# A change to a kernel

A Trainium2 kernel in raw Bass for eight cores. Each change is traced through the code before it is run; then its result is given, and at the end why.

## The inputs

From the reference program:

~~~python
D_MODEL = 2048
BATCH = 8
SEQ = 2048
DEPTH = 2
DEC_BATCH = 8
DEC_SEQ = 16
PAST_LEN = 2048
CHUNK = 64
EPS = 1e-6
A_WIDTH = 1024
A_GROUPS = 4
A_GROUP_DIM = A_WIDTH // A_GROUPS
A_CHUNK = 128
B_HEADS = 16
B_Q_RANK = 512
B_KV_RANK = 512
B_NOPE = 128
B_ROPE = 64
B_VDIM = 128
B_QK = B_NOPE + B_ROPE
B_WIDTH = B_HEADS * B_VDIM
ATTN_SCALE = B_QK ** -0.5
ROPE_BASE = 10000.0
Q_BLOCK = 128
C_WIDTH = 1024
C_CONV = 3
N_BRANCH = 3
IN_SIZES = (A_WIDTH, A_WIDTH, A_WIDTH,
            B_Q_RANK, B_KV_RANK, B_ROPE, B_WIDTH,
            C_WIDTH, C_WIDTH, C_WIDTH, C_WIDTH,
            N_BRANCH * D_MODEL)
IN_SPLITS = tuple(sum(IN_SIZES[:i + 1]) for i in range(len(IN_SIZES) - 1))
N_IN = sum(IN_SIZES)
kernel_name = 'hybrid_chunk_streaming_encoder_step'
def setup_inputs(seed: int = 0) -> dict:
    key = jax.random.key(seed)
    ks = jax.random.split(key, 24)
    def nrm(k, shape, scale):
        return jax.random.normal(k, shape, jnp.float32) * scale
    def gain(k, shape):
        return 1.0 + 0.05 * jax.random.normal(k, shape, jnp.float32)
    return {
        'x_prompt': nrm(ks[0], (BATCH, SEQ, D_MODEL), 1.0),
        'x_sample': nrm(ks[1], (DEC_BATCH, DEC_SEQ, D_MODEL), 1.0),
        'cache_ckv': nrm(ks[2], (DEPTH, DEC_BATCH, PAST_LEN, B_KV_RANK), 1.0),
        'cache_kpe': nrm(ks[3], (DEPTH, DEC_BATCH, PAST_LEN, B_ROPE), 1.0),
        'state_conv': nrm(ks[4], (DEPTH, DEC_BATCH, C_CONV - 1, C_WIDTH), 1.0),
        'norm_gain': gain(ks[5], (DEPTH, D_MODEL)),
        'w_in': nrm(ks[6], (DEPTH, D_MODEL, N_IN), D_MODEL ** -0.5),
        'a_v_gain': gain(ks[7], (DEPTH, A_WIDTH)),
        'a_ws': nrm(ks[8], (DEPTH, A_GROUPS, A_CHUNK, A_CHUNK), A_CHUNK ** -0.5),
        'a_bias': 1.0 + 0.1 * jax.random.normal(ks[9], (DEPTH, A_GROUPS, A_CHUNK), jnp.float32),
        'b_q_gain': gain(ks[10], (DEPTH, B_Q_RANK)),
        'b_w_qb': nrm(ks[11], (DEPTH, B_Q_RANK, B_HEADS * B_QK), B_Q_RANK ** -0.5),
        'b_kv_gain': gain(ks[12], (DEPTH, B_KV_RANK)),
        'b_kr_gain': gain(ks[13], (DEPTH, B_ROPE)),
        'b_w_kvb': nrm(ks[14], (DEPTH, B_KV_RANK, B_HEADS * (B_NOPE + B_VDIM)), B_KV_RANK ** -0.5),
        'b_qn_gain': gain(ks[15], (DEPTH, B_NOPE)),
        'b_qr_gain': gain(ks[16], (DEPTH, B_ROPE)),
        'b_kn_gain': gain(ks[17], (DEPTH, B_NOPE)),
        'c_conv_w': nrm(ks[18], (DEPTH, C_CONV, C_WIDTH), C_CONV ** -0.5),
        'w_pa': nrm(ks[19], (DEPTH, A_WIDTH, D_MODEL), A_WIDTH ** -0.5),
        'w_pb': nrm(ks[20], (DEPTH, B_WIDTH, D_MODEL), B_WIDTH ** -0.5),
        'w_pc': nrm(ks[21], (DEPTH, C_WIDTH, D_MODEL), C_WIDTH ** -0.5),
        'w_out': nrm(ks[22], (DEPTH, D_MODEL, D_MODEL), D_MODEL ** -0.5),
    }
~~~

## The kernel

This version passes the check below. Parts that the changes do not touch are left out, as marked.

~~~python
import bisect
import collections
import numpy as np
import concourse.bass as bass
import concourse.mybir as mybir
from concourse.bass_utils import run_bass_kernel_spmd
F32 = mybir.dt.float32
BF16 = mybir.dt.bfloat16
AF = mybir.ActivationFunctionType
ALU = mybir.AluOpType
D = 2048
EPS = 1e-6
SCALE = 192 ** -0.5
TS = [1040, 1024]
CHS = [[(0, 352), (352, 344), (696, 344)], [(0, 512), (512, 512)]]
C_AU, C_AV, C_AZ, C_CQ, C_CKV, C_KPE, C_BZ = 0, 1024, 2048, 3072, 3584, 4096, 4160
C_CH, C_CB, C_CC, C_CZ, C_G = 6208, 7232, 8256, 9280, 10304
NSLOT = 8
# ... lines 19 to 30 stand in the diff
BIDX = {b: i for i, b in enumerate(BLOCKS)}
class Mem:
    def __init__(self, size):
        self.starts = [0]
        self.segs = {0: [size, None, {}]}
    def _cut(self, at):
        i = bisect.bisect_right(self.starts, at) - 1
        s = self.starts[i]
        if s == at:
# ... lines 40 to 58 left out
    def write(self, lo, hi, add, st):
        i, j = self.span(lo, hi)
        for s in self.starts[i:j]:
            seg = self.segs[s]
            if seg[1] is not None:
                add(seg[1], 'waw')
            for kv in seg[2].items():
                add(kv, 'war')
        for s in self.starts[i + 1:j]:
            del self.segs[s]
        del self.starts[i + 1:j]
        self.segs[lo] = [hi, st, {}]
# ... lines 71 to 82 left out
class Sched:
    def __init__(self, nc, base):
        self.nc = nc
        self.base = base
# ... lines 87 to 96 left out
        self.sb = Mem(1 << 18)
        self.psum = {}
# ... lines 99 to 105 left out
    def ready(self, reads, writes=()):
        t = 0.0
        for aps, write in ((reads, False), (writes, True)):
# ... lines 109 to 122 left out
    def ivals(self, ap):
        dt = mybir.dt.size(ap.dtype)
        dims = list(ap.ap)
        row = dims[0][0]
        off = ap.offset % row if row else ap.offset
        runs = [(off, off + 1)]
        for step, n in reversed(dims[1:]):
            if n == 1 or step == 0:
                continue
            if len(runs) == 1 and step <= runs[0][1] - runs[0][0]:
                runs = [(runs[0][0], runs[0][1] + step * (n - 1))]
            else:
                runs = [(a + step * k, b + step * k) for k in range(n) for a, b in runs]
        b0 = self.base[ap.tensor.name]
        return [(b0 + a * dt, b0 + b * dt) for a, b in runs]
    def deps(self, E, st, reads, writes, rk=(), wk=(), extra=()):
        need = {}
        def add(kv, kind):
            k, v = kv
            if (k == E and E == 'pe') or (k, v) == st:
# ... lines 143 to 148 stand in the diff
                    self.sb.read(lo, hi, add, st)
            elif ap.tensor.name.startswith('ps'):
                b = self.psum.setdefault(ap.tensor.name, [None, {}])
                if b[0]:
                    add(b[0], 'raw')
                for kv in b[1].items():
# ... lines 155 to 171 stand in the diff
                add(b[0], 'raw')
            b[1][st[0]] = max(b[1].get(st[0], 0), st[1])
        for k in wk:
            b = self.dram.setdefault(k, [None, {}])
            if b[0]:
                add(b[0], 'waw')
            for kv in b[1].items():
                add(kv, 'war')
            self.dram[k] = [st, {}]
        for kv in extra:
            add(kv, 'raw')
        at = 0.0
        for k, v in need.items():
            at = max(at, self.time((k, v)) + HOP)
# ... lines 186 to 190 left out
    def op(self, E, fn, reads, writes, inc=True, hold=0.3, lag=0.1, mode=None):
        st = (E, self.cnt[E] + 1)
        at = max(self.t[E], self.deps(E, st, reads, writes))
# ... lines 194 to 205 left out
    def dma(self, Q, out, in_, key, rk=(), wk=(), slow=False, us=None):
        if key not in self.dkeys:
# ... lines 208 to 212 left out
        st = (name, c + 16)
        at = self.deps(Q, st, [in_], [out], rk, wk, [(name, c)] if c else [])
# ... lines 215 to 221 left out
        self.E[Q].dma_start(out=out, in_=in_, **kw).then_inc(self.sem[name], 16)
    def finish(self, Q):
        for name, c in self.dcount.items():
            if self.waited[Q].get(name, 0) < c:
                self.waited[Q][name] = c
                self.E[Q].wait_ge(self.sem[name], c)
class Fifo:
    def __init__(self, tiles):
        self.free_ = collections.deque(tiles)
    def get(self):
        assert self.free_, 'pool is empty'
        return self.free_.popleft()
    def put(self, t):
        self.free_.append(t)
class Banks:
    def __init__(self, S, ps):
        self.S, self.ps = S, ps
# ... lines 239 to 242 left out
        return sorted(self.S.bank_ready(self.ps[b]) for b in self.free_)[n - 1] if n else 0.0
    def get(self):
        assert self.free_, 'no bank'
        b = min(self.free_, key=lambda b: (self.S.bank_ready(self.ps[b]), b))
        self.free_.remove(b)
        return b
    def put(self, b):
        self.free_.append(b)
class Want:
    def __init__(self, banks=0, reads=(), writes=(), pools=(), cond=None, after=None):
        self.banks, self.reads, self.writes, self.pools, self.cond, self.after = banks, reads, writes, pools, cond, after
class Layout:
    pass
def allocate(nc):
    L = Layout()
    L.base = {}
    end = nc.sbuf_usable_end
    start = (nc.sbuf_base + 31) // 32 * 32
    class Region:
        def __init__(self, lo, hi):
            self.at, self.hi = lo, hi
        def tile(self, name, shape, dt, at=None):
            n = mybir.dt.size(dt)
            for s in shape[1:]:
                n *= s
            off = self.at if at is None else at
            t = nc.alloc_sbuf_tensor_at(name, list(shape), dt, offset=off)
            L.base[t.name] = off
            if at is None:
                self.at = (off + n + 31) // 32 * 32
                assert self.at <= self.hi, (name, self.at, self.hi)
            return t
    A = Region(start, end)
    RB = 16 * 1040 * 2
    R0 = A.at
    L.R = [A.tile('R%d' % i, [128, 16, 1040], BF16) for i in range(3)]
    L.Rf = [A.tile('R%df' % i, [128, 8, 1040], F32, at=R0 + i * RB) for i in range(3)]
    L.yc = A.tile('yc', [128, 8, 1040], BF16)
# ... lines 281 to 287 stand in the diff
                            ('cst32', [128, 8, 2], F32), ('ngc', [128, 2, 16], F32), ('kvgc', [128, 2, 4], F32), ('qgc', [128, 2, 4], F32),
                            ('qngc', [128, 2], F32), ('kngc', [128, 2], F32), ('qrc', [128, 2, 2], F32), ('krc', [128, 2], F32),
# ... lines 290 to 295 stand in the diff
        out = {}
        for name, shape, dt in items:
            n = mybir.dt.size(dt)
            for s in shape[1:]:
                n *= s
            for r in regs:
                if r.at + n <= r.hi:
                    out[name] = r.tile(name, shape, dt)
                    break
            else:
                raise AssertionError(('no room', name, [r.hi - r.at for r in regs]))
        return out
    def setof(name, count, shape, dt):
        return [('%s%d' % (name, i), shape, dt) for i in range(count)]
    L.B = []
    L.S = []
    L.P3 = []
    for p in range(4):
        par, t0 = p % 2, p < 2
        items = [('tabC', [128, 1040], F32), ('tabS', [128, 1040], F32)] + setof('F', 6, [128, 512], F32) + [('tabK', [128, 1040], F32)]
# ... lines 316 to 330 left out
        if t0:
# ... lines 332 to 334 left out
            for r in region_set(par):
                at = r.at
                for lo, t in busy:
                    if r.at <= lo < r.hi:
                        regs.append(Region(at, lo))
# ... lines 340 to 342 left out
                        at = (lo + n + 31) // 32 * 32
                regs.append(Region(at, r.hi))
            items = [('ctm1', [128, 4, 512], BF16), ('cfm1', [128, 4, 512], BF16), ('kpc1', [128, 512], BF16)]
            items += [('qab', [128, 4, 256], BF16), ('ctxn', [128, 4, 256], BF16)] + setof('sqS', 3, [128, 512], F32) + setof('ssS', 3, [128, 16], F32)
            items += setof('tS', 2, [128, 256], F32) + setof('PS', 3, [128, 256], BF16) + [('ctn', [16, 512], BF16), ('rsS', [128, 256], F32)]
# ... lines 348 to 363 stand in the diff
    nc = bass.Bass("TRN2", target_bir_lowering=False, dynamic_dma_scratch_size=4096)
    def din(name, shape):
        return nc.dram_tensor(name, list(shape), F32, kind="ExternalInput").ap()
    def dout(name, shape):
        return nc.dram_tensor(name, list(shape), F32, kind="ExternalOutput").ap()
    xt = [din("x0", [16, 128, 1040]), din("x1", [16, 128, 1024])]
# ... lines 370 to 385 left out
    L = allocate(nc)
    ps = [nc.alloc_psum_tensor("ps%d" % i, [128, 512], F32) for i in range(8)]
    S = Sched(nc, L.base)
    def emit(plan):
# ... lines 390 to 392 left out
        def mm(out, lhsT, rhs, start, stop, inc=None, skip=False):
            n = 1
            for d in out.shape[1:]:
                n *= d
            mode = (1 if lhsT.shape[0] <= 64 else 0, 1 if out.shape[0] <= 64 else 0)
            hold = max(n / 2400, 0.11) * (4 if lhsT.dtype == F32 else 1)
            if mode[1] and not start and lhsT.shape[0] == 128:
                hold = 0.01
            S.op('pe', lambda e: e.matmul(out, lhsT=lhsT, rhs=rhs, start=start, stop=stop, skip_group_check=skip), [lhsT, rhs], [out],
                 stop if inc is None else inc, hold, 0.2, mode)
# ... lines 403 to 407 left out
        def act(out, in_, func, bias=None, scale=1.0, accum=None):
            kw = {}
            r = [in_]
            if bias is not None:
                kw['bias'] = bias
                r.append(bias)
            if not isinstance(scale, float):
                r.append(scale)
            if accum is not None:
                kw['accum_out'] = accum
            S.op('act', lambda e: e.activation(out=out, in_=in_, func=func, scale=scale, **kw), r, [out] + ([accum] if accum is not None else []),
                 hold=0.06 + size(in_) / 1200, lag=0.12)
        def tt(out, a, b, op, eng='dve'):
            S.op(eng, lambda e: e.tensor_tensor(out=out, in0=a, in1=b, op=op), [a, b], [out], hold=0.1 + size(a) / (960 if eng == 'dve' else 300), lag=0.06)
# ... lines 422 to 424 left out
        def ts(out, a, s1, s2, op0, op1, eng='dve'):
            S.op(eng, lambda e: e.tensor_scalar(out=out, in0=a, scalar1=s1, scalar2=s2, op0=op0, op1=op1),
                 [a] + [s for s in (s1, s2) if not isinstance(s, float)], [out], hold=0.16 + size(a) / 960, lag=0.06)
        def tsm(out, a, s, eng='dve'):
# ... lines 429 to 433 left out
        def cp(out, a, eng='dve'):
            S.op(eng, lambda e: e.tensor_copy(out=out, in_=a), [a], [out], hold=0.1 + size(a) / 960, lag=0.06)
        def memset(ap, v, eng='dve'):
            S.op(eng, lambda e: e.memset(ap, v), [], [ap])
        W = Layout()
        W.live = {}
        W.free = collections.deque(range(NSLOT))
        W.next = 0
        W.loaded = {}
        def w_issue():
            while plan is not None and W.free and W.next < len(plan):
                key = plan[W.next]
                W.next += 1
# ... lines 447 to 452 stand in the diff
                if key not in W.live:
                    W.live[key] = 0
                    order.append(key)
                return L.W[0]
            assert key in W.loaded, ('no slot for', key, W.loaded)
            return L.W[W.loaded[key]]
        def done(key):
            if plan is None:
                return
            W.free.append(W.loaded.pop(key))
            w_issue()
# ... lines 464 to 474 left out
        G = Banks(S, ps)
# ... lines 476 to 539 left out
        def group(out, K, lhs, rhs, step=True):
            for k in range(K):
                mm(out, lhs(k), rhs(k), k == 0, k == K - 1)
            if step:
                tick()
# ... lines 545 to 556 left out
        memset(L.mean64[0:64, 0:64], 1.0 / 64)
        memset(L.mean64[64:128, 64:128], 1.0 / 64)
        memset(L.mean64f[:, :], 1.0 / 64)
# ... lines 560 to 567 stand in the diff
        def xf(p):
            a = L.Rf[1 - p % 2]
# ... lines 570 to 583 stand in the diff
            xn = L.R[p % 2]
            b = G.get()
            mm(ps[b][:, 0:w], L.onesf[:, :], L.PN[p]['accx'][:, c0:c0 + w], True, True)
# ... lines 587 to 590 left out
            for k in range(16):
                stt(xn[:, k, c0:c0 + w], X(k)[:, c0:c0 + w], L.ngc[:, l, k:k + 1], r[:, 0:w], ALU.mult, ALU.mult)
# ... lines 593 to 598 left out
        def run_pass(p, ti, l, nxt):
            T = TS[ti]
            CH = CHS[ti]
            t0 = ti == 0
            xn = L.R[p % 2]
            hT = L.R[1 - p % 2]
            yb = L.R[2]
            yc, ya = L.yc, L.ya
# ... lines 607 to 609 left out
            B = L.B[p]
# ... lines 611 to 614 left out
            PD = [Fifo([B['Pd%d' % i]]) for i in range(4)]
            HL = Fifo([(B['hl0'], B['hl1'])])
            N = collections.Counter()
            def wb(b):
                return (l, p, b)
            def wv(b, n):
                return need(wb(b))[:, :].rearrange("p (k n) -> p k n", n=n)
            def xr_(c0, w):
                return lambda k: xn[:, k, c0:c0 + w]
# ... lines 624 to 629 stand in the diff
            if not t0:
                S.dma('sp', L.kp[0][0:64, 0:1024], kpsc[l], 'kp0', rk=[('kp', l)], us=4)
                S.dma('sp', L.kp[1][64:128, 0:1024], kpsc[l], 'kp1', rk=[('kp', l)], us=4)
            tsm(B['tabK'][:, 0:T], B['tabK'][:, 0:T], L.krc[:, l:l + 1])
            tsm(B['tabC'][:, 0:T], B['tabC'][:, 0:T], L.qrc[:, l, 0:1])
            tsm(B['tabS'][:, 0:T], B['tabS'][:, 0:T], L.qrc[:, l, 1:2])
            def latent(which, gain, dst, out):
                for ci, (c0, w) in enumerate(CH):
                    bs = []
                    for j in range(4):
# ... lines 640 to 646 left out
                        if j == 0:
                            acc = Fp.get()
# ... lines 649 to 654 left out
                    def fin(c0=c0, w=w, bs=bs, acc=acc):
# ... lines 656 to 661 left out
                        for j in range(4):
                            src = ps[bs[j]][:, 0:w]
# ... lines 664 to 932 left out
            def branch_c():
                for c in range(8):
# ... lines 935 to 971 left out
                    done(wb(('cb', c)))
            filler = (Stream(branch_c()), lambda: 24 * nc_ - N['c'] - (3 if N['s'] < 16 else 0))
            s1, s2, s3, s4 = Stream(p1()), Stream(pv()), Stream(att()), Stream(pre())
            run(lambda: [s1, s2, s4, s3] if N['pre'] * natt < (N['att'] + natt // 16) * npre else [s1, s2, s3, s4], filler, 10 if t0 else 0)
            if t0:
                s5 = Stream(sample_sweep(p, l, ckT, yb, wb, wv))
                run(lambda: [s5], filler)
# ... lines 979 to 1033 stand in the diff
                    else:
                        o = Q['avs%d' % (g % 2)]
                        stt(o[:, :], src, ss[0:m, s:s + 1], gn, ALU.mult, ALU.mult)
# ... lines 1037 to 1043 stand in the diff
                    b = G.get()
                    rb = L.biasr[:, g * 128:(g + 1) * 128].unsqueeze(1).to_broadcast([128, 4, 128])
                    mm(ps[b][:, :].rearrange("p (s t) -> p s t", t=128), L.ones[:, :], rb, True, False)
                    for i in range(4):
                        s = half * 4 + i
                        mm(ps[b][:, i * 128:(i + 1) * 128], vn[:, s, c * 128:(c + 1) * 128], L.wsmT[:, l, g, :], False, i == 3)
                    tick()
                    tt(ya[:, c, half * 512:half * 512 + 512], ps[b][:, :], ya[:, c, half * 512:half * 512 + 512], ALU.mult)
                    G.put(b)
                if t0:
                    b = G.get()
                    mm(ps[b][:, 0:16], L.ones[:, :], L.biasr[:, g * 128:g * 128 + 16], True, False)
# ... lines 1056 to 1154 stand in the diff
            Z = L.B[p] if i == 0 else L.S[p]
            S.dma('pool', Z['ctm%d' % i][:, :, :], ctm_d[l, :, c4 * 4:c4 * 4 + 4, :], 'ctm%d' % i)
            S.dma('pool', Z['cfm%d' % i][:, :, :], cfm_d[l, :, :, c4 * 512:c4 * 512 + 512], 'cfm%d' % i)
            S.dma('pool', Z['kpc%d' % i][0:64, :], kpc_d[l, :, c4 * 512:c4 * 512 + 512], 'kpc%d' % i)
        def sample_sweep(p, l, ckT, yb, wb, wv):
            B = L.B[p]
            Z = dict(L.S[p])
            for k in ('ctm0', 'cfm0', 'kpc0'):
                Z[k] = B[k]
# ... lines 1164 to 1195 left out
            def norms(i):
                m, cf, _, _ = tilev(i)
                ss = Z['ssS%d' % (i % 3)]
                for q in range(4):
# ... lines 1200 to 1206 left out
                    S.op('dve', lambda e: e.reduce_sum(out=ss[0:m, q * 4:q * 4 + 4], in_=s[0:m, :].rearrange("p (h d) -> p h d", d=128),
                                                       axis=mybir.AxisListType.X), [s[0:m, :]], [ss[0:m, q * 4:q * 4 + 4]], hold=0.65)
# ... lines 1209 to 1255 left out
            for h in range(16):
                v = wv(('vv', h // 4), 512)
                o = (h % 4) * 128
                for k in range(4):
                    mm(ps[b][:, h * 16:h * 16 + 16], v[:, k, o:o + 128], Z['ctxn'][:, k, h * 16:h * 16 + 16], h == 0 and k == 0, k == 3,
                       skip=True)
# ... lines 1262 to 1268 left out
        for c0, w in CHS[0]:
# ... lines 1270 to 1288 left out
    with nc.Block() as block:
        @block.sync
        def _(sync_eng):
# ... lines 1292 to 1295 left out
def _tables():
    half = 32
    inv = (np.float32(10000.0) ** (-np.arange(half, dtype=np.float32) / np.float32(half))).astype(np.float32)
    C = np.zeros((2, 128, 1040), np.float32)
    Sn = np.zeros((2, 128, 1040), np.float32)
    K = np.zeros((2, 128, 1040), np.float32)
    for t in range(2):
        pos = np.concatenate([t * 1024 + np.arange(1024), 2048 + np.arange(16)]).astype(np.float32)
        ang = (pos[:, None] * inv[None, :]).astype(np.float32)
        c, s = np.cos(ang).astype(np.float32).T, np.sin(ang).astype(np.float32).T
        c2, s2 = np.concatenate([c, c]), np.concatenate([-s, s])
        C[t] = np.concatenate([c2, c2])
        Sn[t] = np.concatenate([s2, s2])
        K[t] = np.concatenate([c2, s2])
    return C, Sn, K
def _pack(w_in, w_qb, w_kvb, w_pa, w_pb, w_pc, w_out):
    out = np.empty((2, len(BLOCKS), 128, 2048), np.float32)
# ... lines 1313 to 1319 stand in the diff
        for b in BLOCKS:
# ... lines 1321 to 1332 stand in the diff
                a, c = qb[:, 2 * j], qb[:, 2 * j + 1]
                w = np.concatenate([a[:, 0:128], c[:, 0:128], a[:, 128:192], c[:, 128:192], a[:, 160:192], a[:, 128:160], c[:, 160:192], c[:, 128:160]], axis=1)
# ... lines 1335 to 1345 stand in the diff
            elif k == 'kk':
                w = kvb[:, 4 * j:4 * j + 4, 0:128].reshape(512, 512)
            elif k == 'vv':
                w = kvb[:, 4 * j:4 * j + 4, 128:256].reshape(512, 512)
            out[l, BIDX[b]] = rows(w)
    return out
def kernel(x_prompt, x_sample, cache_ckv, cache_kpe, state_conv,
           norm_gain, w_in, a_v_gain, a_ws, a_bias,
# ... lines 1354 to 1360 left out
    C, Sn, K = _tables()
# ... lines 1362 to 1373 left out
    xp, xs = f(x_prompt), f(x_sample)
    cc, ck, sc = f(cache_ckv), f(cache_kpe), f(state_conv)
# ... lines 1376 to 1385 left out
    R = run_bass_kernel_spmd(nc, maps, core_ids=list(range(8))).results
# ... lines 1387 to 1402 left out
    st = lambda v, ax: np.ascontiguousarray(np.stack(v, axis=ax))
    return (st(yp, 0), st(ys, 0), st(kvp, 1), st(pep, 1), st(cvp, 1), st(kvs, 1), st(pes, 1), st(cvs, 1), st(av, 1))
~~~

## The check

Each version is built for the chip and then run in the instruction-level simulator with its race detector on. The run must end, and the outputs must be finite and agree with the reference within bounds. A version can fail by a data race, a semaphore race, a deadlock, NaN or inf, wrong values, a read of memory that it has not written, or a refusal by the build. The simulator fills memory that was never written with NaN and refuses most reads of bytes that still belong to an earlier tile. The race detector takes semaphore waits and drains, with what follows from them, as order. Queue order serves between TensorE's matmuls and transposes, except in the row-tile case below; on another engine it does not order a compute instruction's write after an earlier compute instruction's read, whatever the distance. It also counts as data races, when nothing orders them, two engines on one PSUM bank and 32-partition quadrant, reads included; two matmuls from different row tiles of one tiling mode into one bank and quadrant; and two Pool instructions in which different Q7 cores both read or both write the same 16 partitions, the cores being counted from each operand's start partition. A wait on an engine's compute instruction covers its earlier compute instructions. Most reads of SBUF or PSUM bytes last written under another tensor's name are refused, padding included.

## Change 1, to the kernel above

~~~diff
--- before.py
+++ after.py
@@ -19,12 +19,14 @@
 HOP = 0.13
 def block_names():
     n = [('cq', j) for j in range(4)] + [('ckv', j) for j in range(4)] + [('kpe', 0)]
-    for w, c in (('bz', 16), ('ch', 8), ('cb', 8), ('cc', 8), ('cz', 8), ('az', 8), ('au', 8)):
+    for w, c in (('ch', 8), ('cb', 8), ('cc', 8)):
         n += [(w, j) for j in range(c)]
-    n += [('g', k, j) for k in range(3) for j in range(16)]
+    for w, c in (('cz', 4), ('bz', 8), ('az', 4), ('au', 4), ('wo', 6)):
+        n += [(w, m, i) for m in range(c) for i in range(2)]
+    n += [('g', k, m, i) for k in range(3) for m in range(8) for i in range(2)]
     n += [('av', g, h) for g in range(4) for h in range(2)]
     n += [('wq', p) for p in range(8)] + [('wkv', p) for p in range(8)]
-    n += [('pac', j) for j in range(16)] + [('pb', j) for j in range(16)] + [('wo', j) for j in range(16)]
+    n += [('pa', m) for m in range(8)] + [('pc', m) for m in range(8)] + [('pb', j) for j in range(16)] + [('wn', j) for j in range(12, 16)]
     n += [(w, q) for w in ('kT', 'kk', 'vv') for q in range(4)]
     return n
 BLOCKS = block_names()
@@ -143,6 +145,17 @@
                 return
             if need.get(k, 0) < v:
                 need[k] = v
+        for ap in writes:
+            if ap.tensor.name in self.base:
+                for lo, hi in self.ivals(ap):
+                    self.sb.write(lo, hi, add, st)
+            elif ap.tensor.name.startswith('ps'):
+                b = self.psum.setdefault(ap.tensor.name, [None, {}])
+                if b[0]:
+                    add(b[0], 'waw')
+                for kv in b[1].items():
+                    add(kv, 'war')
+                self.psum[ap.tensor.name] = [st, {}]
         for ap in reads:
             if ap.tensor.name in self.base:
                 for lo, hi in self.ivals(ap):
@@ -155,17 +168,6 @@
                     if kv[0] != E:
                         add(kv, 'raw')
                 b[1][st[0]] = max(b[1].get(st[0], 0), st[1])
-        for ap in writes:
-            if ap.tensor.name in self.base:
-                for lo, hi in self.ivals(ap):
-                    self.sb.write(lo, hi, add, st)
-            elif ap.tensor.name.startswith('ps'):
-                b = self.psum.setdefault(ap.tensor.name, [None, {}])
-                if b[0]:
-                    add(b[0], 'waw')
-                for kv in b[1].items():
-                    add(kv, 'war')
-                self.psum[ap.tensor.name] = [st, {}]
         for k in rk:
             b = self.dram.setdefault(k, [None, {}])
             if b[0]:
@@ -281,7 +283,9 @@
     ya_at = A.at
     L.ya = A.tile('ya', [128, 8, 1040], BF16)
     L.W = [A.tile('W%d' % i, [128, 2048], BF16) for i in range(NSLOT)]
+    kp_at = A.at
     L.kp = [A.tile('kp%d' % i, [128, 2064], BF16) for i in range(2)]
+    A.at = kp_at + 8320
     for name, shape, dt in (('ones', [128, 128], BF16), ('ones0', [128, 128], BF16), ('avg32', [128, 128], BF16), ('mean128', [128, 128], BF16), ('mean64', [128, 128], BF16), ('onesf', [128, 128], F32),
                             ('mean64f', [128, 64], F32),
                             ('ident', [128, 128], BF16), ('wsmT', [128, 2, 4, 128], BF16), ('biasr', [128, 512], BF16), ('cst', [128, 2, 8, 2], BF16),
@@ -290,6 +294,7 @@
                             ('cwc', [128, 2, 3, 8], F32), ('epsc', [128, 1], F32), ('nhalf', [128, 16], F32), ('scv', [128, 2, 8, 2], BF16)):
         setattr(L, name, A.tile(name, shape, dt))
     scr = A.at
+    x_at = (end - 3 * 8320) // 32 * 32
     def region_set(parity):
         return [Region(scr, end), Region(ya_at, ya_at + RB // 2), Region(R0 + (1 - parity) * RB + RB // 2, R0 + (2 - parity) * RB)]
     def place(regs, items):
@@ -348,16 +353,21 @@
             L.S[-1] = place(regs, items)
         h_at = R0 + (1 - par) * RB
         d = {'vn': Region(h_at, h_at + RB).tile('vn', [128, 9, 1024], BF16)}
-        d.update(place([Region(scr, end)], setof('sl', 3, [128, 512], BF16) + [('avg', [128, 1024], F32), ('ssv', [128, 16], F32), ('junk', [128, 256], BF16)]
-                       + setof('avs', 2, [16, 256], F32)))
+        free = [Region(h_at + 18432, h_at + RB), Region(scr, x_at)]
+        d.update(place(free, [('avg', [128, 1024], F32), ('ssv', [128, 16], F32), ('junk', [128, 256], BF16)] + setof('avs', 2, [16, 256], F32)
+                       + [('Sa', [128, 1024], BF16)] + setof('sl', 4, [128, 520], BF16) + setof('ct', 5, [128, 520], F32)))
         L.P3.append(d)
-    L.P4 = place([Region(scr, end)], setof('sgm', 6, [128, 512], BF16) + setof('t', 4, [128, 512], F32))
-    L.P5 = place([Region(scr, end)], setof('xr', 3, [128, 1040], F32) + setof('sqf', 2, [128, 512], F32))
+    L.P4 = place([Region(scr, x_at)], [('Sa', [128, 1024], BF16)] + setof('sg', 3, [128, 1040], BF16) + setof('ct', 5, [128, 520], F32))
+    L.P4.update(place([Region(kp_at, kp_at + 8320)], setof('acc', 2, [128, 1040], F32)))
+    L.X = place([Region(x_at, end)], setof('xs', 3, [128, 8, 520], BF16))
     L.PN = []
     for d in L.B:
         at = L.base[d['vcur0'].name]
-        assert at >= scr + 16576 and L.base[d['vcur1'].name] == at + 4096
+        assert at >= scr + 12480 and at == L.base[L.B[0]['vcur0'].name] and L.base[d['vcur1'].name] == at + 4096
         L.PN.append(place([Region(at, at + 8192)], [('accx', [128, 1040], F32)] + setof('rsx', 1, [128, 512], F32)))
+    L.P5 = place([Region(scr, at), Region(at + 8192, end)], setof('xr', 4, [128, 1040], F32) + setof('sqf', 2, [128, 520], F32) + [('Sa', [128, 1024], BF16)]
+                 + setof('ct', 4, [128, 520], F32))
+    L.H = place([Region(L.base[L.yc.name], ya_at + RB // 2), Region(kp_at, kp_at + 8320)], setof('hs', 5, [128, 8, 520], BF16))
     L.C0 = place([Region(scr, end)], [('iot', [128, 128], F32), ('tril', [128, 128], F32), ('wsr', [128, 4, 128], F32), ('b32', [64, 512], F32)])
     return L
 def build():
@@ -447,6 +457,8 @@
                 s = W.free.popleft()
                 W.loaded[key] = s
                 l, b = key[0], key[2]
+                if b[0] == 'sum':
+                    continue
                 S.dma('pool', L.W[s][:, :], wst[l, BIDX[b]], 'W%d' % s)
         def need(key):
             if plan is None:
@@ -560,8 +572,6 @@
         memset(L.epsc[:, :], EPS)
         memset(L.nhalf[:, :], -0.5)
         memset(L.biasr[:, :], 0.0)
-        memset(L.kp[0][64:128, :], 0.0)
-        memset(L.kp[1][0:64, :], 0.0)
         for t, d in ((L.ngc, ngc_d), (L.kvgc, kvg_d), (L.qgc, qg_d), (L.qngc, qng_d), (L.kngc, kng_d), (L.qrc, qrc_d), (L.krc, krc_d), (L.cwc, cwc_d)):
             S.dma('sp', t.ap() if hasattr(t, 'ap') and callable(t.ap) else t[:], d, 'c_' + t.name)
         S.dma('pool', L.scv[:], scv_d, 'c_scv')
@@ -570,14 +580,14 @@
             return lambda n: (a[:, n] if n < 8 else L.Rf[2][:, n - 8])
         sqp = Fifo([L.P5['sqf0'], L.P5['sqf1']])
         XN = collections.Counter()
-        def stat(p, x, n, c0, w):
+        def stat(p, x, n, c0, w, eng='dve'):
             acc = L.PN[p]['accx'][:, c0:c0 + w]
             if n == 0:
                 act(acc, x, AF.Square)
             else:
                 q = sqp.get()
                 act(q[:, 0:w], x, AF.Square)
-                tt(acc, acc, q[:, 0:w], ALU.add)
+                tt(acc, acc, q[:, 0:w], ALU.add, eng)
                 sqp.put(q)
         def xnorm(p, l, c0, w):
             X = xf(p)
@@ -624,6 +634,8 @@
             def rsqrt(r, src, scale, eps):
                 act(r, src, AF.Ln, bias=eps, scale=scale)
                 act(r, r, AF.Exp, scale=-0.5)
+            memset(L.kp[0][64:128, :], 0.0)
+            memset(L.kp[1][0:64, :], 0.0)
             S.dma('sp', B['tabK'][:, 0:T], rK[ti, :, 0:T], 'tabK', us=4)
             S.dma('sp', B['tabC'][:, 0:T], rC[ti, :, 0:T], 'tabC', us=4)
             S.dma('sp', B['tabS'][:, 0:T], rS[ti, :, 0:T], 'tabS', us=4)
@@ -979,55 +991,137 @@
             if not filler[0].over:
                 run(lambda: [filler[0]])
             Q = L.P3[p]
-            SL = Fifo([Q['sl%d' % i] for i in range(3)])
+            H = T // 2
+            subs = [(0, 260), (260, 260)] if t0 else [(0, 512)]
+            fq = collections.deque()
+            def fill(n):
+                for _ in range(min(n, len(fq))):
+                    fq.popleft()()
+            def drain():
+                while fq:
+                    fq.popleft()()
+            ready = set()
+            def prep(key, Z):
+                y = ('sum',) + key
+                def half(i):
+                    def fn():
+                        x0, x1 = need(wb(key + (0,))), need(wb(key + (1,)))
+                        o = 1024 * i
+                        tt(need(wb(y))[:, o:o + 1024], x1[:, o:o + 1024], x0[:, 1024 - o:2048 - o], ALU.add)
+                    return fn
+                def diff():
+                    x0, x1 = need(wb(key + (0,))), need(wb(key + (1,)))
+                    tt(x1[:, :], x1[:, :], x0[:, :], ALU.subtract)
+                def both():
+                    x0 = need(wb(key + (0,)))
+                    tt(Z['Sa'][:, :], x0[:, 0:1024], x0[:, 1024:2048], ALU.add)
+                    ready.add(key)
+                fq.extend([half(0), half(1), diff, both])
+            def mixes(x, xs):
+                b11, b12, b21, b22 = x[:, 0:8, 0:H], x[:, 0:8, H:T], x[:, 8:16, 0:H], x[:, 8:16, H:T]
+                x1, x6, x7, d21, d12 = xs
+                return [lambda: tt(x6, b11, b12, ALU.add), lambda: tt(x7, b21, b22, ALU.add), lambda: tt(x1, b11, b22, ALU.add),
+                        lambda: tt(d21, b21, b11, ALU.subtract), lambda: tt(d12, b12, b22, ALU.subtract)]
+            def quad(key, Z, CT, x, xs, use, nxt_):
+                if key not in ready:
+                    drain()
+                x0 = need(wb(key + (0,)))[:, :].rearrange("p (h k n) -> p h k n", h=2, n=128)
+                x1 = need(wb(key + (1,)))[:, :].rearrange("p (h k n) -> p h k n", h=2, n=128)
+                y = need(wb(('sum',) + key))[:, :].rearrange("p (h k n) -> p h k n", h=2, n=128)
+                sa = Z['Sa'][:, :].rearrange("p (k n) -> p k n", n=128)
+                def prod(bs, lhs, rhs, first):
+                    for b, (s, w) in zip(bs, subs):
+                        for k in range(8):
+                            mm(ps[b][:, 0:w], lhs(k), rhs(k, s, w), first and k == 0, k == 7, skip=not first)
+                def part(out, a, b, op):
+                    for i, (s, w) in enumerate(subs):
+                        tt(out[:, s:s + w], ps[a[i]][:, 0:w], b[:, s:s + w], op)
+                def copy(bs):
+                    t = CT.get()
+                    for b, (s, w) in zip(bs, subs):
+                        act(t[:, s:s + w], ps[b][:, 0:w], AF.Copy)
+                        G.put(b)
+                    return t
+                def banks():
+                    return [G.get() for _ in subs]
+                def give(bs):
+                    for b in bs:
+                        G.put(b)
+                a = banks()
+                prod(a, lambda k: y[:, 0, k, :], lambda k, s, w: x[:, 8 + k, H + s:H + s + w], True)
+                t1 = copy(a)
+                c = banks()
+                prod(c, lambda k: y[:, 1, k, :], lambda k, s, w: x[:, k, s:s + w], True)
+                done(wb(('sum',) + key))
+                t2 = copy(c)
+                z = banks()
+                prod(z, lambda k: sa[:, k, :], lambda k, s, w: xs[0][:, k, s:s + w], True)
+                part(t1, z, t1, ALU.subtract)
+                if nxt_ is not None:
+                    prep(*nxt_)
+                fill(3)
+                q = banks()
+                prod(q, lambda k: x0[:, 0, k, :], lambda k, s, w: xs[3][:, k, s:s + w], True)
+                t = CT.get()
+                part(t, q, t2, ALU.add)
+                use(1, 0, t)
+                fill(1)
+                prod(z, lambda k: x0[:, 1, k, :], lambda k, s, w: xs[4][:, k, s:s + w], False)
+                done(wb(key + (0,)))
+                t = CT.get()
+                part(t, z, t1, ALU.subtract)
+                use(0, 1, t)
+                fill(1)
+                prod(q, lambda k: x1[:, 0, k, :], lambda k, s, w: xs[2][:, k, s:s + w], False)
+                part(t1, q, t1, ALU.add)
+                give(q)
+                use(0, 0, t1)
+                fill(1)
+                prod(z, lambda k: x1[:, 1, k, :], lambda k, s, w: xs[1][:, k, s:s + w], False)
+                done(wb(key + (1,)))
+                part(t2, z, t2, ALU.subtract)
+                give(z)
+                use(1, 1, t2)
+                fill(2)
+            zs = [(w, m) for w, n in (('cz', 4), ('bz', 8), ('az', 4), ('au', 4)) for m in range(n)]
+            gs = [('g', k, m) for m in range(8) for k in (0, 2, 1)]
+            ws = [('wo', m) for m in range(6)]
+            seq = [(k, L.P3[p]) for k in zs] + [(k, L.P4) for k in gs] + [(k, L.P5) for k in ws]
+            after = {seq[i][0]: (seq[i + 1] if i + 1 < len(seq) else None) for i in range(len(seq))}
+            prep(*seq[0])
+            xs = [L.X['xs%d' % i][:, :, 0:H] for i in range(3)] + [xn[:, 8:16, 0:H], xn[:, 0:8, H:T]]
+            mix = mixes(xn, xs)
+            fq.extend(mix[0:3])
             S.dma('sp', Q['avg'][:, :], avg_d[l].partition_broadcast(128), 'avg')
             tsm(Q['avg'][:, :], Q['avg'][:, :], 16.0)
-            def fm(which, c, fn):
-                v = wv((which, c), 128)
-                for c0, w in CH:
-                    b = G.get()
-                    group(ps[b][:, 0:w], 16, lambda k: v[:, k, :], xr_(c0, w))
-                    fn(b, c0, w)
-                    G.put(b)
-                done(wb((which, c)))
-            def times_silu(t):
-                def fn(b, c0, w):
-                    s = SL.get()
-                    act(s[:, 0:w], ps[b][:, 0:w], AF.Silu)
-                    tt(t[:, c0:c0 + w], t[:, c0:c0 + w], s[:, 0:w], ALU.mult)
-                    SL.put(s)
-                return fn
-            for c in range(8):
-                fm('cz', c, times_silu(yc[:, c]))
-            for c in range(16):
-                fm('bz', c, times_silu(yb[:, c]))
-            for c in range(8):
-                fm('az', c, lambda b, c0, w: act(ya[:, c, c0:c0 + w], ps[b][:, 0:w], AF.Silu))
-            for c in range(8):
-                fm('au', c, lambda b, c0, w: tt(ya[:, c, c0:c0 + w], ps[b][:, 0:w], ya[:, c, c0:c0 + w], ALU.mult))
             vn = Q['vn']
             for g in range(4):
                 vv = [wv(('av', g, i), 256) for i in range(2)]
-                banks = []
+                banks_ = []
                 ss = Q['ssv']
-                subs = [(s, s * 128, 128) for s in range(8)] + ([(8, 1024, 16)] if t0 else [])
-                for s, a, m in subs:
+                tiles = [(s, s * 128, 128) for s in range(8)] + ([(8, 1024, 16)] if t0 else [])
+                for s, a, m in tiles:
                     if s % 2 == 0:
                         b = G.get()
-                        banks.append(b)
+                        banks_.append(b)
                     o = ps[b][0:m, (s % 2) * 256:(s % 2) * 256 + 256]
                     group(o, 16, lambda k: xn[:, k, a:a + m], lambda k: vv[k // 8][:, k % 8, :], step=s % 2 == 1)
                     if s % 2 == 1 or s == 8:
                         for i in ((0, 1) if s < 8 else (0,)):
                             q = 8 if s == 8 else s - 1 + i
                             act(Q['junk'][0:m, :], ps[b][0:m, i * 256:i * 256 + 256], AF.Square, accum=ss[0:m, q:q + 1])
+                        fill(1)
                 for i in range(2):
                     done(wb(('av', g, i)))
+                if g == 3:
+                    drain()
+                    for fn in mix[3:5]:
+                        fn()
                 parts = [(0, 8, 128)] + ([(8, 9, 16)] if t0 else [])
                 for a, z, m in parts:
                     rsq(ss[0:m, a:z], 256 * EPS)
-                for s, a, m in subs:
-                    src = ps[banks[s // 2]][0:m, (s % 2) * 256:(s % 2) * 256 + 256]
+                for s, a, m in tiles:
+                    src = ps[banks_[s // 2]][0:m, (s % 2) * 256:(s % 2) * 256 + 256]
                     gn = Q['avg'][0:m, g * 256:(g + 1) * 256]
                     if s < 8:
                         stt(vn[0:m, s, g * 256:(g + 1) * 256], src, ss[0:m, s:s + 1], gn, ALU.mult, ALU.mult)
@@ -1037,7 +1131,38 @@
                         S.dma('sp', o_av[l, :, g * 256:(g + 1) * 256], o[:, :], 'avs%d' % (g % 2))
                         cp(vn[0:m, 8, g * 256:(g + 1) * 256], o[:, :])
                     if s % 2 == 1 or s == 8:
-                        G.put(banks[s // 2])
+                        G.put(banks_[s // 2])
+            SL = Fifo([Q['sl%d' % i] for i in range(4)])
+            CT = Fifo([Q['ct%d' % i] for i in range(5)])
+            def gated(dst, m):
+                def use(i, h, t):
+                    o = dst[:, 2 * m + i, h * H:h * H + H]
+                    s = SL.get()
+                    act(s[:, 0:H], t[:, 0:H], AF.Silu)
+                    CT.put(t)
+                    def fn():
+                        tt(o, o, s[:, 0:H], ALU.mult)
+                        SL.put(s)
+                    fq.append(fn)
+                return use
+            def use_az(m):
+                def use(i, h, t):
+                    act(ya[:, 2 * m + i, h * H:h * H + H], t[:, 0:H], AF.Silu)
+                    CT.put(t)
+                return use
+            def use_au(m):
+                def use(i, h, t):
+                    o = ya[:, 2 * m + i, h * H:h * H + H]
+                    def fn():
+                        tt(o, t[:, 0:H], o, ALU.mult)
+                        CT.put(t)
+                    fq.append(fn)
+                return use
+            for key in zs:
+                w, m = key
+                use = gated(yc, m) if w == 'cz' else gated(yb, m) if w == 'bz' else use_az(m) if w == 'az' else use_au(m)
+                quad(key, Q, CT, xn, xs, use, after[key])
+            drain()
             for c in range(8):
                 g = c // 2
                 for half in range(2):
@@ -1056,99 +1181,116 @@
                     mm(ps[b][:, 0:16], vn[0:16, 8, c * 128:(c + 1) * 128], L.wsmT[0:16, l, g, 0:16], False, True)
                     tt(ya[:, c, 1024:1040], ps[b][:, 0:16], ya[:, c, 1024:1040], ALU.mult)
                     G.put(b)
-            SG = Fifo([L.P4['sgm%d' % i] for i in range(6)])
-            TP = Fifo([L.P4['t%d' % i] for i in range(4)])
-            for n in range(16):
-                gv = [wv(('g', k, n), 128) for k in range(3)]
-                pac = wv(('pac', n), 128)
-                pb = wv(('pb', n), 128)
-                for c0, w in CH:
-                    sg = []
-                    for k in range(3):
-                        b = G.get()
-                        group(ps[b][:, 0:w], 16, lambda q: gv[k][:, q, :], xr_(c0, w))
-                        s = SG.get()
-                        act(s[:, 0:w], ps[b][:, 0:w], AF.Sigmoid)
-                        G.put(b)
-                        sg.append(s)
-                    tmp = []
-                    for k, K, wt, o, y in ((0, 8, pac, 0, ya), (2, 8, pac, 8, yc), (1, 16, pb, 0, yb)):
-                        b = G.get()
-                        group(ps[b][:, 0:w], K, lambda q: wt[:, o + q, :], lambda q: y[:, q, c0:c0 + w])
-                        t = TP.get()
-                        tt(t[:, 0:w], ps[b][:, 0:w], sg[k][:, 0:w], ALU.mult)
-                        G.put(b)
-                        SG.put(sg[k])
-                        tmp.append(t)
-                        if k == 2:
-                            tt(tmp[0][:, 0:w], tmp[0][:, 0:w], t[:, 0:w], ALU.add)
-                        if k == 1:
-                            tt(hT[:, n, c0:c0 + w], tmp[0][:, 0:w], t[:, 0:w], ALU.add)
-                    for t in tmp:
-                        TP.put(t)
-                for k in range(3):
-                    done(wb(('g', k, n)))
-                done(wb(('pac', n)))
-                done(wb(('pb', n)))
-            XR = Fifo([L.P5['xr%d' % i] for i in range(3)])
+            SG = Fifo([L.P4['sg%d' % i] for i in range(3)])
+            CT = Fifo([L.P4['ct%d' % i] for i in range(5)])
+            acc = [L.P4['acc%d' % i] for i in range(2)]
+            for m in range(8):
+                for k, K, wn, y in ((0, 8, 'pa', ya), (2, 8, 'pc', yc), (1, 16, 'pb', yb)):
+                    sg = [SG.get(), SG.get()]
+                    def use(i, h, t):
+                        act(sg[i][:, h * H:h * H + H], t[:, 0:H], AF.Sigmoid)
+                        CT.put(t)
+                    quad(('g', k, m), L.P4, CT, xn, xs, use, after['g', k, m])
+                    for i in range(2):
+                        if K == 8:
+                            w_ = wv((wn, m), 128)[:, 8 * i:8 * i + 8, :]
+                        else:
+                            w_ = wv((wn, 2 * m + i), 128)
+                        for c0, w in CH:
+                            b = G.get()
+                            group(ps[b][:, 0:w], K, lambda q: w_[:, q, :], lambda q: y[:, q, c0:c0 + w])
+                            o = acc[i][:, c0:c0 + w]
+                            if k == 0:
+                                tt(o, ps[b][:, 0:w], sg[i][:, c0:c0 + w], ALU.mult)
+                                G.put(b)
+                            else:
+                                t = CT.get()
+                                tt(t[:, 0:w], ps[b][:, 0:w], sg[i][:, c0:c0 + w], ALU.mult)
+                                G.put(b)
+                                tt(o if k == 2 else hT[:, 2 * m + i, c0:c0 + w], o, t[:, 0:w], ALU.add)
+                                CT.put(t)
+                            fill(1)
+                        SG.put(sg[i])
+                        if K == 16:
+                            done(wb((wn, 2 * m + i)))
+                    if K == 8:
+                        done(wb((wn, m)))
+            XR = Fifo([L.P5['xr%d' % i] for i in range(4)])
+            CT = Fifo([L.P5['ct%d' % i] for i in range(4)])
             src = xt[ti] if l == 0 else xmid[ti]
             inq = []
             def load_r(n):
                 t = XR.get()
                 S.dma('sp', t[:, 0:T], src[n], 'r_' + t.name, rk=[('xm', ti, n)])
                 inq.append(t)
+            hs = [L.H['hs%d' % i][:, :, 0:H] for i in range(5)]
+            hmix = mixes(hT, hs)
+            hmix = [hmix[2], hmix[3], hmix[4], hmix[1], hmix[0]]
+            for fn in hmix[0:3]:
+                fn()
+            for fn in reversed(hmix[3:5]):
+                fq.appendleft(fn)
             load_r(0)
             load_r(1)
             nti, nl = nxt if nxt else (None, None)
             if l == 1 and nxt:
                 load_x(nti, p + 1)
             X = xf(p + 1)
-            def outproj(n, v, c0, w, t):
-                b = G.get()
-                group(ps[b][:, 0:w], 16, lambda k: v[:, k, :], lambda k: hT[:, k, c0:c0 + w])
-                if l == 0:
-                    tt(X(n)[:, c0:c0 + w], ps[b][:, 0:w], t[:, c0:c0 + w], ALU.add)
-                    stat(p + 1, X(n)[:, c0:c0 + w], n, c0, w)
-                else:
-                    tt(t[:, c0:c0 + w], ps[b][:, 0:w], t[:, c0:c0 + w], ALU.add)
-                G.put(b)
             def store(n, t):
                 if l == 0:
                     S.dma('sp', xmid[ti][n], X(n)[:, 0:T], ('xs', n % 4), wk=[('xm', ti, n)])
                 else:
                     S.dma('sp', yo[ti][n], t[:, 0:T], 'y_' + t.name)
                 XR.put(t)
-            for n in range(13):
-                v = wv(('wo', n), 128)
-                t = inq.pop(0)
-                for c0, w in CH:
-                    outproj(n, v, c0, w, t)
+            def outproj(n, u, c0, w, t, eng):
+                if l == 0:
+                    tt(X(n)[:, c0:c0 + w], u, t[:, c0:c0 + w], ALU.add)
+                    stat(p + 1, X(n)[:, c0:c0 + w], n, c0, w, eng)
+                else:
+                    tt(t[:, c0:c0 + w], u, t[:, c0:c0 + w], ALU.add)
+            def use_wo(m, xr2, eng):
+                def use(i, h, t):
+                    def fn():
+                        outproj(2 * m + i, t[:, 0:H], h * H, H, xr2[i], eng)
+                        CT.put(t)
+                    fq.append(fn)
+                return use
+            for m in range(6):
+                load_r(2 * m + 2)
+                load_r(2 * m + 3)
+                xr2 = [inq.pop(0), inq.pop(0)]
+                quad(('wo', m), L.P5, CT, hT, hs, use_wo(m, xr2, 'pool'), after['wo', m])
+                drain()
                 if l == 1 and nxt:
+                    for n in (2 * m, 2 * m + 1):
+                        for c0, w in CHS[nti]:
+                            stat(p + 1, X(n)[:, c0:c0 + w], n, c0, w, 'pool')
+                for i in range(2):
+                    store(2 * m + i, xr2[i])
+            load_r(14)
+            load_r(15)
+            last = (12, 13, 14, 15)
+            if l == 1 and nxt:
+                for n in last:
                     for c0, w in CHS[nti]:
-                        stat(p + 1, X(n)[:, c0:c0 + w], n, c0, w)
-                done(wb(('wo', n)))
-                store(n, t)
-                if n + 2 < 16:
-                    load_r(n + 2)
-            load_r(15)
-            if l == 1 and nxt:
-                for n in (13, 14, 15):
-                    for c0, w in CHS[nti]:
-                        stat(p + 1, X(n)[:, c0:c0 + w], n, c0, w)
-            vs = {n: wv(('wo', n), 128) for n in (13, 14, 15)}
-            tl = {n: inq.pop(0) for n in (13, 14, 15)}
+                        stat(p + 1, X(n)[:, c0:c0 + w], n, c0, w, 'dve')
+            vs = {n: wv(('wn', n), 128) for n in last}
+            tl = {n: inq.pop(0) for n in last}
             todo = list(CHS[nti]) if nxt else []
             for ci, (c0, w) in enumerate(CH):
-                for n in (13, 14, 15):
-                    outproj(n, vs[n], c0, w, tl[n])
+                for n in last:
+                    b = G.get()
+                    group(ps[b][:, 0:w], 16, lambda k: vs[n][:, k, :], lambda k: hT[:, k, c0:c0 + w])
+                    outproj(n, ps[b][:, 0:w], c0, w, tl[n], 'dve')
+                    G.put(b)
                 while todo and todo[0][0] + todo[0][1] <= c0 + w:
                     a, z = todo.pop(0)
                     if a + z < TS[nti]:
                         defer(1, lambda a=a, z=z: xnorm(p + 1, nl, a, z))
                     else:
                         fins.append((Want(1, reads=[L.PN[p + 1]['accx'][:, a:a + z]]), lambda a=a, z=z: xnorm(p + 1, nl, a, z)))
-            for n in (13, 14, 15):
-                done(wb(('wo', n)))
+            for n in last:
+                done(wb(('wn', n)))
                 store(n, tl[n])
         def sweep_load(p, l, c4):
             i = c4 % 2
@@ -1313,7 +1455,11 @@
     def rows(w):
         k = w.shape[0] // 128
         return w.reshape(k, 128, w.shape[1]).transpose(1, 0, 2).reshape(128, -1)
-    start = {'cq': C_CQ, 'ckv': C_CKV, 'bz': C_BZ, 'ch': C_CH, 'cb': C_CB, 'cc': C_CC, 'cz': C_CZ, 'az': C_AZ, 'au': C_AU}
+    start = {'cq': C_CQ, 'ckv': C_CKV, 'ch': C_CH, 'cb': C_CB, 'cc': C_CC}
+    pair = {'cz': C_CZ, 'bz': C_BZ, 'az': C_AZ, 'au': C_AU}
+    def quad(w, i):
+        n1, n2 = w[:, 0:128], w[:, 128:256]
+        return np.concatenate([n2[1024:2048], n1[0:1024]] if i == 0 else [n1[1024:2048], n2[0:1024]], axis=0)
     for l in range(2):
         qb = w_qb[l].reshape(512, 16, 192)
         kvb = w_kvb[l].reshape(512, 16, 256)
@@ -1321,12 +1467,14 @@
             k, j = b[0], b[1]
             if k in start:
                 w = w_in[l][:, start[k] + 128 * j:start[k] + 128 * j + 128]
+            elif k in pair:
+                w = quad(w_in[l][:, pair[k] + 256 * j:pair[k] + 256 * j + 256], b[2])
             elif k == 'kpe':
                 e = w_in[l][:, C_KPE:C_KPE + 64]
                 w = np.concatenate([e, e[:, 32:64], e[:, 0:32]], axis=1)
             elif k == 'g':
-                a = C_G + 2048 * j + 128 * b[2]
-                w = w_in[l][:, a:a + 128]
+                a = C_G + 2048 * j + 256 * b[2]
+                w = quad(w_in[l][:, a:a + 256], b[3])
             elif k == 'av':
                 w = w_in[l][1024 * b[2]:1024 * b[2] + 1024, C_AV + 256 * j:C_AV + 256 * j + 256]
             elif k == 'wq':
@@ -1335,11 +1483,14 @@
             elif k == 'wkv':
                 a, c = kvb[:, 2 * j], kvb[:, 2 * j + 1]
                 w = np.concatenate([a[:, 0:128], c[:, 0:128], a[:, 128:256], c[:, 128:256]], axis=1)
-            elif k == 'pac':
-                w = np.concatenate([w_pa[l][:, 128 * j:128 * j + 128], w_pc[l][:, 128 * j:128 * j + 128]], axis=0)
+            elif k in ('pa', 'pc'):
+                w = (w_pa if k == 'pa' else w_pc)[l][:, 256 * j:256 * j + 256]
+                w = np.concatenate([w[:, 0:128], w[:, 128:256]], axis=0)
             elif k == 'pb':
                 w = w_pb[l][:, 128 * j:128 * j + 128]
             elif k == 'wo':
+                w = quad(w_out[l][:, 256 * j:256 * j + 256], b[2])
+            elif k == 'wn':
                 w = w_out[l][:, 128 * j:128 * j + 128]
             elif k == 'kT':
                 w = kvb[:, 4 * j:4 * j + 4, 0:128].transpose(1, 2, 0).reshape(512, 512)
~~~

### Trace

1. Hunks in order.
 - Block names: pair blocks `(w, m, i)`, `pa`/`pc` per pair, `wn` for 12 to 15.
 - `deps`: writes are registered before reads.
 - `allocate`: `kp` gets 8320 bytes; `P3`, `P4`, `X`, `P5`, `H` are laid out anew.
 - `w_issue`: `sum` keys take a slot without a DMA.
 - The `kp` memsets move into each pass; `stat` gets an engine argument.
 - `run_pass`: seven-product `quad` replaces the `cz`, `bz`, `az`, `au`, gate and most output projections, with a work queue `fq`, fifos `CT`, `SL`, `SG`, `XR`, and sums `xs`, `hs`.
 - `_pack`: `quad(w, i)` packs four sub-blocks.

2. `deps`. For an in-place op, `sb.write` first adds the old writer as `waw` and the old readers as `war`, then stores `[hi, st, {}]`. The read meets itself and `(k, v) == st` returns. The old writer is already in `need`. PSUM is the same: `b[0]` and `b[1]` are added before the replacement. A read wider than the write still finds its old writer on the rest. No edge is lost.

3. Algebra. `quad(w, 0)` gives [A22, A11] and `quad(w, 1)` gives [A12, A21], eight k tiles each. `half(0)`: `x1[0:1024] + x0[1024:2048]` = A12+A11. `half(1)`: A21+A22. `diff`: A12-A22 and A21-A11. `both`: A11+A22. Products: a = M5, c = M2, z = M1, so t1 = M1-M5. q = M4 gives t = M4+M2 = C21, `use(1, 0)`. z = M1+M3 gives z-t1 = M3+M5 = C12, `use(0, 1)`. q = M4+M7 plus t1 = C11, `use(0, 0)`. z = M1+M3+M6 minus t2 = C22, `use(1, 1)`. All four are right.

4. Do the reopened sums hold? `prod(..., False)` has start false, and banks z and q stay held until `give`, so no other start clears their written bits; by the Trainium skill's PSUM page the next matmul adds. The vector read in `part` is registered on the bank before the next write. With t0 the subs are 260 wide, two banks each; z and q make four.

5. In-place differences in `xn`. `mix[3:5]` overwrites B21 and B12. The three sums x6, x7, x1 sit in `fq` and `drain()` at g == 3 runs them first; the last `av` matmuls are already emitted. Later reads take B22 (`x[8+k, H+s]`) and B11, untouched. The `hT` differences go to separate `hs` tiles, so the `wn` blocks see `hT` whole.

6. Weight slots. At most the current x0, x1 and the next x0, x1, sum are held, five of eight; `done` of a sum precedes `prep`. `av` holds two plus three. Fine.

7. `SL` and `CT` in the first phase. One gated quad pushes 4 + 4 and fills 3+1+1+1+2 = 8; `SL` peaks at 2. In `au`, `CT` peaks at 4 of 5.

8. Does the prep of `('g', 0, 0)` write `P4['Sa']` over a live `Q` tile? P3's high piece has 14848 bytes: 4096+64+512+2048+2048 = 8768, four `sl` of 1056 with padding make 12992, leaving 1856, too little for `ct` of 2080. So `ct0` starts at `scr`, and `P4['Sa']` lies on it. The fifo turns [a,b,c,d,e] into [e,c,d,a,b] per quad, a 5-cycle. After 19 quads it is [3,4,1,2,0]: the last `au` quad uses 3, 4, 1, 2 and not `ct0`. It holds.

9. Space of P4. `scr` = start + 99840 + 33280 + 32768 + 8320 + 6176 = start + 180384. P4 takes 2048 + 6240 + 10400 = 18688, and `x_at` is `end` minus 24960. If 4096 bytes of scratch come off 229376, end is 225280 and the slack is 1248 minus start. The values of `sbuf_base` and `sbuf_usable_end` are not printed; tight, with no overflow shown.

10. `kp`. The `acc` tiles and `hs4` overwrite it; each pass writes the zero halves anew under the name `kp`. The live halves are written by the DMA or by left-out lines.

11. `stat` on pool: accumulator and square lie in SBUF, fp32, starting at partition 0; legal. `sqf` is 520 wide for H = 520.

12. `wo` quad, first trip, l == 0. `fq` starts as [x7, x6]; `prep` adds four; `fill(3)` runs x7, x6, half(0). `use(1, 0)` pushes f10, fill runs half(1). `use(0, 1)` pushes f01, fill runs diff; x7 is ready for q. `use(0, 0)` pushes f00, fill runs both. `use(1, 1)` pushes f11; `fill(2)` runs f10, then f01; `drain()` runs f00, f11. `CT` holds four of four, enough.

13. In what order does `stat` see n? f10 is `outproj(1, ..., 0, H)`, f01 is `outproj(0, ..., H, H)`, f00 is `outproj(0, ..., 0, H)`, f11 is n = 1 at H. `stat` sets the accumulator only under `if n == 0: act(acc, x, AF.Square)`; otherwise it runs `tt(acc, acc, q[:, 0:w], ALU.add, eng)`. For columns H to T the order is n = 0, then 1. For columns 0 to H it is n = 1 first: it reads `PN[p+1]['accx']` before anything in this round wrote it.

14. What is in those bytes? `accx` lies at the address of `vcur0` (`at = L.base[d['vcur0'].name]`), a tile of the pass that has just run, and possibly under `xs` too. No printed line writes `PN[p+1]['accx']` earlier: `stat(p + 1, ...)` is its only printed writer. So the pool add reads bytes last written under another tensor's name, or never written. Were it allowed, f00 would overwrite and n = 1's square would be lost from the mean over 2048 rows. The old loop ran n = 0 first on all columns.

15. The l == 1 route. There `stat` runs after `drain()` in the order 2m, 2m+1, with n = 0 first. It is sound, but the l == 0 pass comes first.

16. Remaining places. `XR` holds four of four and `store` returns two. `SG` takes two of three. The last g quad preps `P5['Sa']` after M1; its exact place depends on `vcur0`, which is left out, though address tracking orders the access.

17. Weighing. The early read of `accx` is certain on every schedule, because emission order fixes it and the semaphores order it properly, so it is no race. Tight space could refuse the build first, with no printed evidence. The forecast is that the simulator refuses the pool add's read of `accx` in the first l == 0 pass; the lost square would only count if that read went through.

Verdict before the run: it reads memory that it has not written, or goes out of bounds (chance of passing: 4 in 100).

### Result

The version read memory that it had not written, or went out of bounds.

~~~text
RuntimeError: Attempt to read data for sbuf tensor accx_360 (id: 323) accessed memory that's potentially conflicting with
  - xs1_356 (line 271, 
~~~

## Trying a fix

Steps 13 and 14 found this fault. The refused read of accx_360 is the one for n = 1, columns 0 to H, on bytes last named xs1_356; line 271 belongs to xs1, and the message is cut there. Repair: square whichever of n = 0 and 1 comes first per column range.

~~~diff
--- before.py
+++ after.py
@@ -581,7 +581,9 @@
         sqp = Fifo([L.P5['sqf0'], L.P5['sqf1']])
         XN = collections.Counter()
+        begun = set()
         def stat(p, x, n, c0, w, eng='dve'):
             acc = L.PN[p]['accx'][:, c0:c0 + w]
-            if n == 0:
+            if n < 2 and (p, c0) not in begun:
+                begun.add((p, c0))
                 act(acc, x, AF.Square)
             else:
~~~

For l == 0 the first pair now overwrites at n = 1 for column 0 and at n = 0 for column H; the other two calls add. The bound n < 2 keeps the chunk starts of the wn blocks adding. The l == 1 order is unchanged. No bytes or pool counts move. Remaining risks are tile overlaps that depend on left-out addresses and bf16 rounding of the block sums; both weigh less than the fault removed. Chance of passing: 77 in 100.

The patched version passed the check.

The run confirms that the early `accx` read is gone and that the outputs stay within bounds; the patched version was not run on a chip. The patch cures the fault: both squares now enter the sum, `deps` orders the n = 0 add after the n = 1 square as it orders any other access, and no part of the change is given up. The key `(p, c0)` serves the `l == 1` route equally, where n = 0 still comes first.

## Why change 1 failed

The deciding rule is the check's: most reads of bytes last written under another tensor's name are refused, however well the semaphores order them. An accumulator must therefore be written on each column range before the first add reads it there; a start tied to a fixed block index does that only where that block comes first. Before the change the loop over n ran n = 0 on every column range before n = 1, which protected `if n == 0:`.

A chip would be harmed (not run): by the code, the later n = 0 `act(acc, x, AF.Square)` would overwrite the n = 1 term, so the normalisation of half the columns would lose one block of squares.

The trace in hindsight. The forecast before the run was right, by the right cause: steps 12 and 13 derived the use order and step 14 the stale `accx` read. The result bears out step 14's "possibly under `xs` too". Step 5 is false in its reason: "`drain()` at g == 3 runs them first". `fq` holds 4 + 3 = 7 entries, and `fill(1)` runs at least four times per g, so all seven have run by the end of g == 1. The order it concluded still holds. Step 9 left space open because the base and end are not printed; the run reached the simulator, which settles that it fits. Step 16's place of `P5['Sa']` rested on left-out lines, and the pass of the patched version shows no refusal there.

To carry over. When a loop over output blocks is replaced by a scheme that finishes quadrants in another order, check each running sum whose start is tied to a block index, such as `if n == 0`, against the first index that actually reaches every column range.
